# A change to a kernel

A Trainium2 kernel in Tile. Each change is traced through the code before it is run; then its result is given, and at the end why.

## The inputs

From the reference program:

~~~python
D_MODEL = 1024
BATCH = 1
SEQ = 1024
DEPTH = 1
MEM_LEN = 256
MIX_W = 512
N_BRANCH = 3
CONV_K = 3
SB_HEADS = 8
SB_HEAD_DIM = MIX_W // SB_HEADS
SB_BLOCK = 128
RWKV_HEADS = 8
RWKV_HEAD = MIX_W // RWKV_HEADS
DECAY_LORA = 64
ICLR_LORA = 64
GATE_LORA = 128
VRES_LORA = 32
DECAY_SCALE = math.exp(-0.5)
CA_HEADS = 4
CA_HEAD_DIM = D_MODEL // CA_HEADS
FFN_DIM = 2816
FFN_CONV_K = 3
RMS_EPS = 1e-6
GN_EPS = 64e-5
CONV_COLS = 3 * MIX_W
SB_COLS = 3 * MIX_W
GATE_COLS = N_BRANCH * D_MODEL
RWKV_COLS = 3 * MIX_W + DECAY_LORA + ICLR_LORA + GATE_LORA
COMB_COLS = CONV_COLS + SB_COLS + GATE_COLS + RWKV_COLS
OFF_SB = CONV_COLS
OFF_GATE = OFF_SB + SB_COLS
OFF_RWKV = OFF_GATE + GATE_COLS
kernel_name = "hybrid_gated_conv_stickbreak_rwkv7_block"
_drawn_inputs = setup_inputs
def setup_inputs(seed: int = 0) -> dict:
    key = jax.random.key(seed)
    ks = iter(jax.random.split(key, 48))
    def nrm(shape, scale):
        return jax.random.normal(next(ks), shape, jnp.float32) * scale
    def gain(shape):
        return 1.0 + nrm(shape, 0.02)
    L, Lv, D, W, F = DEPTH, DEPTH - 1, D_MODEL, MIX_W, FFN_DIM
    return {
        "x": nrm((BATCH, SEQ, D), 1.0),
        "mem": nrm((BATCH, MEM_LEN, D), 1.0),
        "norm_mix": gain((L, D)),
        "w_comb": nrm((L, D, COMB_COLS), D ** -0.5),
        "conv_w": nrm((L, CONV_K, W), 0.5),
        "mu_rwkv": jax.random.uniform(next(ks), (L, RWKV_COLS), jnp.float32),
        "w0": 0.5 + nrm((L, W), 0.5),
        "w_lora": nrm((L, DECAY_LORA, W), 0.1),
        "a0": nrm((L, W), 0.3),
        "a_lora": nrm((L, ICLR_LORA, W), 0.1),
        "g_lora": nrm((L, GATE_LORA, W), GATE_LORA ** -0.5),
        "k_k": 1.0 + nrm((L, W), 0.1),
        "k_a": 1.0 + nrm((L, W), 0.1),
        "r_k": nrm((L, RWKV_HEADS, RWKV_HEAD), 0.1),
        "lnx_w": gain((L, W)),
        "lnx_b": nrm((L, W), 0.02),
        "w_vres": nrm((Lv, D, VRES_LORA), D ** -0.5),
        "mu_vres": jax.random.uniform(next(ks), (Lv, VRES_LORA), jnp.float32),
        "v0": nrm((Lv, W), 0.3),
        "v_lora": nrm((Lv, VRES_LORA, W), 0.1),
        "branch_proj": nrm((L, N_BRANCH, W, D), W ** -0.5),
        "gate_b": nrm((L, N_BRANCH, D), 0.01),
        "w_mix_out": nrm((L, D, D), D ** -0.5),
        "norm_ca": gain((L, D)),
        "norm_mem": gain((L, D)),
        "ca_wq": nrm((L, D, D), D ** -0.5),
        "ca_wkv": nrm((L, D, 2 * D), D ** -0.5),
        "ca_wo": nrm((L, D, D), D ** -0.5),
        "norm_ffn": gain((L, D)),
        "ffn_up": nrm((L, D, 2 * F), D ** -0.5),
        "ffn_conv_w": nrm((L, FFN_CONV_K, 2 * F), 0.5),
        "ffn_conv_b": nrm((L, 2 * F), 0.02),
        "ffn_down": nrm((L, F, D), F ** -0.5),
        "norm_final": gain((D,)),
    }
def setup_inputs(seed=0):
    import zlib
    import numpy as np
    out = dict(_drawn_inputs(seed))
    spreads = {}
    factors = {'norm_mix': 2.794,
     'k_k': 8.0,
     'lnx_w': 8.0,
     'lnx_b': 8.0,
     'gate_b': 8.0,
     'norm_ca': 8.0,
     'norm_mem': 8.0,
     'norm_ffn': 5.396,
     'ffn_conv_b': 5.024,
     'norm_final': 2.842}
    for name, (base, spread) in spreads.items():
        noise = np.random.default_rng([zlib.crc32(name.encode()), seed]).standard_normal(out[name].shape)
        drawn = base * np.exp(spread * noise) if base else spread * noise
        out[name] = jnp.asarray(drawn.astype(out[name].dtype))
    for name, factor in factors.items():
        out[name] = (out[name] * factor).astype(out[name].dtype)
    return out
~~~

## The kernel

This version passes the check below. Parts that the changes do not touch are left out, as marked.

~~~python
import math
from contextlib import ExitStack
import concourse.bass as bass
import concourse.tile as tile
from concourse import mybir
from concourse.masks import make_identity
F32 = mybir.dt.float32
F32R = mybir.dt.float32r
AF = mybir.ActivationFunctionType
ALU = mybir.AluOpType
PSUM = bass.MemoryType.PSUM
DRAM = bass.MemoryType.DRAM
P = 128
D = 1024
T = 1024
KD = D // P
W = 512
MEM = 256
FF = 2816
NF = FF // P
NT = T // P
DS = math.exp(-0.5)
RMS_EPS = 1e-6
GN_EPS = 64e-5
OFF_SB = 3 * W
OFF_GATE = 6 * W
OFF_RWKV = OFF_GATE + 3 * D
SEG = 256
NSEG = T // SEG
CH = 64
CPS = SEG // CH
RIGHT = "right"
AX = mybir.AxisListType.X
FILL = "ggm" * 12 + "cccc"
FILL_R = 37
FILL_S = 2
MERGE = (0, 2, 1)
POOL_X = (4, 5, 6, 7)
POOL_T = ("t1", "t3", "t4")
AHEAD_TILES = 2
GROUPS = (2, 2, 3, 3, 3, 4, 4)
def hybrid_block(tc, A, out):
    nc = tc.nc
    v_, s_, g_, pe = nc.vector, nc.scalar, nc.gpsimd, nc.tensor
    dma = nc.sync.dma_start
    root = ExitStack()
    def pool(stack, name, bufs=1, space=None, side=None):
        kw = dict(name=name, bufs=bufs)
        if side is not None:
            kw["side"] = side
        if space is not None:
            kw["space"] = space
        if space is not DRAM:
            kw["reuse_waits"] = "tile"
        return stack.enter_context(tc.tile_pool(**kw))
    def f32(ap):
        return ap.bitcast(F32)
    with root:
        const = pool(root, "const")
        pd = pool(root, "pd", 2, PSUM)
        pq = pool(root, "pq", 4, PSUM)
        dram = pool(root, "dram", 1, DRAM)
        def PD():
            return pd.tile([P, 1024], F32, name="pd")
        def PQ():
            return pq.tile([P, 512], F32, name="pq")
        gate_d = dram.tile([3, KD, P, T], F32, name="gate_d")
        y_d = dram.tile([3, P, 4, T], F32, name="y_d")
        AR_d = dram.tile([NSEG, P, 4, CPS, 2, CH], F32, name="AR_d")
        BK_d = dram.tile([NSEG, P, 4, CPS, 2, CH], F32, name="BK_d")
        v_d = dram.tile([P, 4, T], F32, name="v_d")
        bon_d = dram.tile([P, 4, T], F32, name="bon_d")
        g_d = dram.tile([P, 4, T], F32, name="g_d")
        mk_d = dram.tile([P, 8, MEM], F32, name="mk_d")
        h_d = dram.tile([NT, P, D], F32, name="h_d")
        hid_d = dram.tile([NF, P, T], F32, name="hid_d")
        mv_d = dram.tile([P, 2, D], F32, name="mv_d")
        ident = const.tile([P, P], F32, name="ident")
# ... lines 79 to 81 left out
        bm = mcon.tile([P, P], F32, name="bm")
# ... lines 83 to 85 left out
        gm = mcon.tile([P, P], F32, name="gm")
        g_.memset(gm, 1.0)
        for r0 in (0, 64):
            g_.affine_select(out=gm[r0:r0 + 64, 0:64], in_=gm[r0:r0 + 64, 0:64],
                             compare_op=ALU.is_gt, fill=0.0, base=0,
                             pattern=[[1, 64]], channel_multiplier=-1)
            g_.affine_select(out=gm[r0:r0 + 64, 64:128], in_=gm[r0:r0 + 64, 64:128],
                             compare_op=ALU.is_ge, fill=0.0, base=0,
                             pattern=[[1, 64]], channel_multiplier=-1)
        PC = mcon.tile([P, 4, 16], F32, name="PC")
        prm = mcon.tile([P, 78], F32, name="prm")
        prf = const.tile([P, 176], F32, name="prf")
        omm = mcon.tile([P, 14], F32, name="omm")
# ... lines 99 to 101 left out
        OF = {n: o for n, o, _ in prm_src}
        def flat(ap):
            n = len(ap.shape)
            names = " ".join("abcd"[:n])
            return ap.rearrange(f"{names} -> ({names})") if n > 1 else ap
        def params():
            with tc.tile_pool(name="prow", bufs=1, reuse_waits="tile") as pr:
                rows = pr.tile([78, P], F32, name="rows")
                for n, o, r in prm_src:
                    dma(rows[o:o + r, :], flat(A[n]).rearrange("(r p) -> r p", p=P))
                ps = PQ()
                pe.transpose(out=ps[:, 0:78], in_=rows, identity=ident[0:78, 0:78])
                s_.copy(prm, ps[:, 0:78])
                v_.tensor_scalar(omm, prm[:, 0:14], -1.0, 1.0, ALU.mult, ALU.add)
                cw = A["ffn_conv_w"][0]
                for half in range(2):
                    rf = pr.tile([88, P], F32, name=f"rf{half}")
                    if half == 0:
                        dma(rf, cw[0:2].rearrange("k (r p) -> (k r) p", p=P))
                    else:
                        dma(rf[0:44, :], cw[2].rearrange("(r p) -> r p", p=P))
                        dma(rf[44:88, :], A["ffn_conv_b"][0].rearrange("(r p) -> r p", p=P))
                    ps = PQ()
                    pe.transpose(out=ps[:, 0:88], in_=rf, identity=ident[0:88, 0:88])
                    s_.copy(prf[:, half * 88:half * 88 + 88], ps[:, 0:88])
        def col(name, j):
            return prm[:, OF[name] + j:OF[name] + j + 1]
        def bcast_row(pl, ap, name):
            t = pl.tile([P, D], F32, name=name)
            dma(t, ap.to_broadcast([P, D]))
            return t
        def rsqrt(pl, v, n):
            r = pl.tile([P, n], F32, name="rs", bufs=4)
            t = pl.tile([P, n], F32, name="rt", bufs=4)
            s_.activation(t, v, AF.Sqrt)
            v_.reciprocal(r, t)
            v_.tensor_tensor(t, r, r, ALU.mult)
            v_.tensor_tensor(t, t, v, ALU.mult)
            v_.tensor_scalar(t, t, -0.5, 1.5, ALU.mult, ALU.add)
            v_.tensor_tensor(r, r, t, ALU.mult)
            return r
        def rms(pl, xt, junk=None):
            if junk is None:
                junk = pl.tile([P, D], F32, name="junk")
            ss = pl.tile([P, 1], F32, name="ss", bufs=4)
            s_.activation(junk, xt, AF.Square, accum_out=ss)
            v_.tensor_scalar(ss, ss, 1.0 / D, RMS_EPS, ALU.mult, ALU.add)
            return rsqrt(pl, ss, 1)
        def norm_T(pl, xts, gb, hi, lo, ahead=1, on_pool=()):
            ready = []
            for i in range(len(xts) + ahead):
                if i < len(xts):
                    if i in on_pool:
                        xg = pl.tile([P, D], F32, name="xg", bufs=2)
                        g_.tensor_tensor(xg, xts[i], gb, ALU.mult)
                    else:
                        xg = None
                    ready.append((xg, rms(pl, xts[i])))
                if i < ahead:
                    continue
                t = i - ahead
                xg, rs = ready.pop(0)
                xs = pl.tile([P, D], F32, name="xs", bufs=2)
                if xg is None:
                    v_.scalar_tensor_tensor(xs, xts[t], rs, gb, ALU.mult, ALU.mult)
                else:
                    v_.tensor_scalar(xs, xg, rs, None, ALU.mult)
                for b in range(2):
                    ps = PQ()
                    for j in range(4):
                        pe.transpose(out=ps[:, j * P:(j + 1) * P],
                                     in_=xs[:, (4 * b + j) * P:(4 * b + j + 1) * P],
                                     identity=ident)
                    p3 = ps.rearrange("p (j t) -> p j t", j=4)
                    o = (slice(None), slice(4 * b, 4 * b + 4), slice(t * P, (t + 1) * P))
                    s_.copy(hi[o], p3)
                    v_.tensor_tensor(lo[o], p3, f32(hi[o]), ALU.subtract)
        def split_tile(pl, src, shape, lo_e="dve", tag="w", parts=2, rbufs=3):
            lo = pl.tile(shape, F32R, name=tag + "l")
            hi = pl.tile(shape, F32R, name=tag + "h")
            n = shape[1] // parts
            for q in range(parts):
                sl = slice(q * n, (q + 1) * n)
                raw = pl.tile([P, n] + list(shape[2:]), F32, name=tag + "r", bufs=rbufs)
                with tc.high_priority(offset=400):
                    dma(raw, src[:, sl])
                with tc.high_priority(offset=100):
                    s_.copy(hi[:, sl], raw)
                    (v_ if lo_e == "dve" else g_).tensor_tensor(lo[:, sl], raw, f32(hi[:, sl]),
                                                                ALU.subtract)
            return hi, lo
        def dense_fm(ps, wh, wl, xh, xl, nk, kw, half_outer=False):
            def three(k, h):
                o = ps[:, h * 512:(h + 1) * 512]
                pe.matmul(o, wh(k), xh(k, h), start=k == 0, stop=False)
                pe.matmul(o, wh(k), xl(k, h), start=False, stop=False)
                pe.matmul(o, wl(k), xh(k, h), start=False, stop=k == nk - 1)
            if half_outer:
                for h in range(2):
                    for k in range(nk):
                        three(k, h)
            else:
                for k in range(nk):
                    for h in range(2):
# ... lines 206 to 213 left out
        xn_hi = xnp.tile([P, KD, T], F32R, name="xn_hi")
        xn_lo = xnp.tile([P, KD, T], F32R, name="xn_lo")
        w_comb = A["w_comb"][0].rearrange("(k p) c -> p k c", p=P)
        def proj(pl, c0, half_outer=False, **kw):
            wh, wl = split_tile(pl, w_comb[:, :, c0:c0 + P], [P, KD, P], **kw)
            ps = PD()
            dense_fm(ps, lambda k: wh[:, k, :], lambda k: wl[:, k, :],
                     lambda k, h: xn_hi[:, k, h * 512:(h + 1) * 512],
                     lambda k, h: xn_lo[:, k, h * 512:(h + 1) * 512], KD, None, half_outer)
            return ps
        wf = pool(mix, "wf", 2)
        mst = ExitStack()
        mnp = pool(mst, "memn", side=RIGHT)
        mT = mnp.tile([P, KD, MEM], F32R, name="mT_hi")
        mTl = mnp.tile([P, KD, MEM], F32R, name="mT_lo")
        with tc.tile_pool(name="start", bufs=1, reuse_waits="tile") as sp:
            xts = [sp.tile([P, D], F32, name="xt", bufs=8) for _ in range(NT)]
            with tc.high_priority(offset=500):
                for i in range(NT):
                    dma(xts[i], A["x"][0, i * P:(i + 1) * P, :])
# ... lines 234 to 238 left out
            xts = [sp.tile([P, D], F32, name="xt", bufs=8) for _ in range(2)]
# ... lines 240 to 242 left out
        def bcast_T(pl, vals, tag):
            bc = pl.tile([P, T], F32, name=tag).rearrange("p (a b) -> p a b", b=64)
            s_.copy(bc, vals[:, 0:16][:, :, None].to_broadcast([P, 16, 64]))
            return bc
        with ExitStack() as st:
            wp = wf
            kp = pool(st, "kp", 1)
            raw = kp.tile([P, T], F32, name="k")
            lw, gw = raw[:, 0:W], raw[:, W:]
            dma(lw[0:64, :], A["w_lora"][0])
            dma(lw[64:128, :], A["a_lora"][0])
            dma(gw, A["g_lora"][0])
            def stacked(r0, tag):
                hi = kp.tile([P, W], F32R, name=tag + "h")
                lo = kp.tile([P, W], F32R, name=tag + "l")
                src = lw[r0:r0 + 64, :]
                s_.copy(hi[0:64, :], src)
                s_.copy(hi[64:128, :], src)
                s_.mul(lo[64 - r0:128 - r0, :], src, 0.0)
                v_.tensor_tensor(lo[r0:r0 + 64, :], src, f32(hi[r0:r0 + 64, :]), ALU.subtract)
                return hi, lo
            ww, wa = stacked(0, "ww"), stacked(64, "wa")
            gwh = kp.tile([P, W], F32R, name="gwh")
            gwl = kp.tile([P, W], F32R, name="gwl")
            s_.copy(gwh, gw)
            v_.tensor_tensor(gwl, gw, f32(gwh), ALU.subtract)
            bmr = kp.tile([P, P], F32R, name="bmr")
            v_.tensor_copy(bmr, bm)
            rm = kp.tile([P, T], F32, name="rm")
            v_.memset(rm, 1.0)
            v_.memset(rm[:, ::CH], 0.0)
            def shifted(c, idx, tag, bufs=1, half_outer=False):
                ps = proj(wp, OFF_RWKV + c * P, half_outer)
                t = kp.tile([P, T], F32, name=tag, bufs=bufs)
                s_.activation(t, ps, AF.Identity, scale=omm[:, idx:idx + 1])
                v_.scalar_tensor_tensor(t[:, 1:T], ps[:, 0:T - 1], prm[:, idx:idx + 1],
                                        t[:, 1:T], ALU.mult, ALU.add)
                return t
            xl = shifted(12, 12, "r", half_outer=True)
            s_.activation(xl[0:64, :], xl[0:64, :], AF.Tanh)
            xw = kp.tile([P, T], F32R, name="xw")
            xa = kp.tile([P, T], F32R, name="xa")
# ... lines 285 to 290 left out
            xgh = kp.tile([P, T], F32R, name="rkh")
            xgl = kp.tile([P, T], F32R, name="rkl")
            s_.copy(xgh, xg)
            v_.tensor_tensor(xgl, xg, f32(xgh), ALU.subtract)
            def small(use, *terms):
                for h in range(2):
                    tk = slice(h * 512, (h + 1) * 512)
                    ps = PQ()
                    for i, (w, x) in enumerate(terms):
                        pe.matmul(ps, w, x[:, tk], start=i == 0, stop=i == len(terms) - 1)
                    use(tk, ps)
            for p in range(4):
                cs_ = slice(p * P, (p + 1) * P)
                gt = kp.tile([P, T], F32, name="gt", bufs=2)
# ... lines 305 to 307 left out
            for p in range(4):
                cs_ = slice(p * P, (p + 1) * P)
                sg = kp.tile([P, T], F32, name="sg")
                small(lambda t, ps: s_.activation(sg[:, t], ps, AF.Sigmoid, bias=col("w0", p)),
                      (ww[0][:, cs_], xw), (ww[1][:, cs_], xw))
                a = kp.tile([P, T], F32, name="a", bufs=2)
                small(lambda t, ps: s_.activation(a[:, t], ps, AF.Sigmoid, bias=col("a0", p)),
                      (wa[0][:, cs_], xa), (wa[1][:, cs_], xa))
                cs = kp.tile([P, T], F32, name="cs")
# ... lines 317 to 319 left out
                Pt = kp.tile([P, T], F32, name="Pt")
# ... lines 321 to 323 left out
                AR = kp.tile([P, 16, 2, CH], F32, name="AR")
                BK = kp.tile([P, 16, 2, CH], F32, name="BK")
                def c3(t):
                    return t.rearrange("p (c t) -> p c t", t=CH)
                k = shifted(4 + p, 4 + p, "k")
                kkr = kp.tile([P, T], F32, name="kkr")
                s_.activation(kkr, k, AF.Identity, scale=col("k_k", p))
                nv = kp.tile([P, 16], F32, name="nv", bufs=2)
                for hf in range(2):
# ... lines 333 to 337 left out
                    sq = kp.tile([P, 8, 64], F32, name="sq", bufs=2)
                    s_.activation(sq.rearrange("p a t -> p (a t)"), ps, AF.Square)
                    v_.reduce_sum(out=nv[:, 8 * hf:8 * hf + 8], in_=sq, axis=AX)
                nr = kp.tile([P, 16], F32, name="nr", bufs=2)
                s_.activation(nr, nv, AF.Sqrt)
                v_.tensor_scalar(nr, nr, 1e-30, None, ALU.max)
                ni = kp.tile([P, 16], F32, name="ni", bufs=2)
# ... lines 345 to 371 left out
                rk = kp.tile([P, T], F32, name="bc")
                v_.scalar_tensor_tensor(rk, r, col("r_k", p), k, ALU.mult, ALU.mult)
                rkh = kp.tile([P, T], F32R, name="rkh")
                rkl = kp.tile([P, T], F32R, name="rkl")
# ... lines 376 to 379 left out
                bon = kp.tile([P, T], F32, name="gt", bufs=2)
# ... lines 381 to 384 left out
        def conv_tile(j):
            ps = proj(wf, W + j * P, lo_e="pool")
            u = ftp.tile([P, T], F32, name="ft")
# ... lines 388 to 390 left out
            t = ftp.tile([P, T], F32, name="ft")
# ... lines 392 to 399 left out
        def gate_tile(n, j):
            ps = proj(wf, OFF_GATE + n * D + j * P, lo_e="pool")
            t = ftp.tile([P, T], F32, name="ft")
            s_.activation(t, ps, AF.Sigmoid, bias=col("gate_b", n * KD + j))
            dma(gate_d[n, j], t)
        wkv = A["ca_wkv"][0].rearrange("(k p) c -> p k c", p=P)
        def mem_k_tile(c):
            wh, wl = split_tile(wf, wkv[:, :, c * P:(c + 1) * P], [P, KD, P], lo_e="pool")
            ps = PD()
            o = ps[:, 0:MEM]
            for k in range(KD):
                pe.matmul(o, wh[:, k, :], mT[:, k, :], start=k == 0, stop=False)
                pe.matmul(o, wh[:, k, :], mTl[:, k, :], start=False, stop=False)
                pe.matmul(o, wl[:, k, :], mT[:, k, :], start=False, stop=k == KD - 1)
            t = ftp.tile([P, T], F32, name="ft")
            s_.copy(t[:, 0:MEM], o)
            dma(mk_d[:, c, :], t[:, 0:MEM])
        def mem_v_tile(c):
# ... lines 418 to 429 left out
            t = ftp.tile([P, T], F32, name="ft")
# ... lines 431 to 438 left out
        def fill(n):
            for _ in range(min(n, len(fillers))):
                fillers.pop(0)()
        with ExitStack() as st:
            rp = pool(st, "rp", 1)
            S = rp.tile([P, 4, P], F32, name="S", bufs=2)
            v_.memset(S, 0.0)
            def group_norm(yt, t0):
                tk = slice(t0, t0 + P)
                mn = rp.tile([P, 8], F32, name="mn", bufs=2)
# ... lines 449 to 451 left out
                sq = rp.tile([P, 8, 64], F32, name="sqb")
                s_.activation(sq, yt, AF.Square)
                nv = rp.tile([P, 8], F32, name="nv", bufs=2)
# ... lines 455 to 463 left out
                bon = rp.tile([P, 4, P], F32, name="bon")
                dma(bon, bon_d[:, :, tk])
                gt = rp.tile([P, 4, P], F32, name="gt")
                dma(gt, g_d[:, :, tk])
                z = rp.tile([P, 4, P], F32, name="z")
# ... lines 469 to 474 left out
            for s in range(NSEG):
                t0 = s * SEG
                AR = rp.tile([P, 4, CPS, 2, CH], F32, name="ARs")
                dma(AR.rearrange("p a c x t -> p (a c x t)"),
                    AR_d[s].rearrange("p a c x t -> p (a c x t)"))
                BK = rp.tile([P, 4, CPS, 2, CH], F32, name="BKs")
                dma(BK.rearrange("p a c x t -> p (a c x t)"),
                    BK_d[s].rearrange("p a c x t -> p (a c x t)"))
                v3 = rp.tile([P, 4, SEG + CH], F32, name="v3")
# ... lines 484 to 488 left out
                G = rp.tile([P, CPS, 8, P], F32, name="G")
# ... lines 490 to 501 left out
                n_d = dram.tile([2, 32, 32, 32], F32, name=f"n_d{s}")
                y3_d = dram.tile([3, 32, 32, 32], F32, name=f"y3_d{s}")
# ... lines 504 to 507 left out
                N = rp.tile([64, 32, 32], F32, name="slv", bufs=3)
                dma(N.rearrange("s i t -> s (i t)"), n_d.rearrange("b s i t -> (b s) (i t)"))
                Y = rp.tile([64, 32, 32], F32, name="slv", bufs=3)
                g_.memset(Y, 0.0)
                g_.memset(Y.rearrange("s i t -> s (i t)")[:, ::33], 1.0)
                for j in range(31, 0, -1):
                    n = 32 - j
                    tm = rp.tile([64, 256], F32, name="tm", bufs=2)
# ... lines 516 to 519 left out
                YT = rp.tile([32, 32, 32], F32, name="slv", bufs=3)
# ... lines 521 to 523 left out
                Y11T = rp.tile([32, 32, 32], F32, name="slv", bufs=3)
                dma(Y11T, y3_d[2].rearrange("s i t -> i s t"))
                Y22 = rp.tile([32, 32, 32], F32, name="slv", bufs=3)
# ... lines 527 to 531 left out
                Am = rp.tile([32, 32, 32], F32, name="slv", bufs=3)
# ... lines 533 to 548 left out
                for c in range(CPS):
                    BKT = rp.tile([P, 4, P], F32, name="BKT", bufs=2)
# ... lines 551 to 555 left out
                    UV = rp.tile([P, 8, 64], F32, name="UV", bufs=2)
# ... lines 557 to 561 left out
                    PCm = rp.tile([P, 4, P], F32, name="PCm")
# ... lines 563 to 572 left out
                    X = rp.tile([64, 8, 64], F32, name="X", bufs=2)
# ... lines 574 to 584 left out
                    S2 = rp.tile([P, 4, P], F32, name="S", bufs=2)
# ... lines 586 to 594 left out
                    if c % 2 == 0:
                        yt = rp.tile([P, 8, 64], F32, name="yt", bufs=2)
                    r0 = 64 * (c % 2)
                    s_.copy(yt[r0:r0 + 64].rearrange("p a t -> p (a t)"), po[0:64])
                    S = S2
# ... lines 600 to 603 left out
        with ExitStack() as st:
# ... lines 605 to 609 left out
            def branch_y(yp, rpool, tag, n):
                yh = yp.tile([P, 4, T], F32R, name="yh")
                yl = yp.tile([P, 4, T], F32R, name="yl")
                for k in range(4):
                    yr = rpool.tile([P, T], F32, name=tag)
                    dma(yr, y_d[n][:, k, :])
                    s_.copy(yh[:, k, :], yr)
                    v_.tensor_tensor(yl[:, k, :], yr, f32(yh[:, k, :]), ALU.subtract)
                return yh, yl
            def branch(n, j, y, wpool, rpool, tag):
# ... lines 620 to 623 left out
                gt = rpool.tile([P, T], F32, name=tag)
# ... lines 625 to 631 left out
            def sb_proj(p):
                pp = sps[p % 2]
                ps = proj(wp, OFF_SB + 1024 + p * P)
                vf = sp.tile([P, T], F32, name="vf")
                s_.copy(vf, ps)
                vt = pp.tile([P, 8, 2, 2, 64], F32R, name="vt")
# ... lines 638 to 649 left out
                for h in range(2):
                    a0, b0 = 64 * h, 64 - 64 * h
                    t = pp.tile([P, T], F32R, name="ks", bufs=2)
# ... lines 653 to 657 left out
                for h in range(2):
                    a0, b0 = 64 * h, 64 - 64 * h
                    t = pp.tile([P, T], F32R, name="qh", bufs=2)
                    u = pp.tile([P, T], F32R, name="ql", bufs=2)
# ... lines 662 to 667 left out
                return vt, ks, qh, ql
            def scores(i, n, Z, B, qh, ql, ks):
                if n <= 512:
                    cuts = [(0, max(n, 256))]
# ... lines 672 to 692 left out
            def weighted(p, h, m, Zs, vt, yo):
                po = PQ()
                for jj in range(m + 1):
# ... lines 696 to 701 left out
                    ah = sp.tile([P, 512], F32R, name="ah", bufs=3)
                    al = sp.tile([P, 512], F32R, name="al", bufs=3)
# ... lines 704 to 713 left out
                tp = sp.tile([P, 256], F32, name="tp", bufs=2)
# ... lines 715 to 720 left out
            def flush(keep=0):
                while len(late) > keep:
                    weighted(*late.pop(0))
            def sb_att(p, vt, ks, qh, ql):
                yo = sp.tile([P, T], F32, name="yo", bufs=1)
                for h in range(2):
                    for m in range(4):
                        Zs = []
                        for i in (2 * m, 2 * m + 1):
                            Z = sp.tile([P, T], F32, name="Z", bufs=4)
                            B = sp.tile([P, T], F32, name="B", bufs=2)
                            scores(i, P * (i + 1), Z, B, qh[h], ql[h], ks[h])
                            Zs.append(Z)
                        late.append((p, h, m, Zs, vt, yo))
                        flush(1)
# ... lines 736 to 746 left out
            h = [hp.tile([P, D], F32, name=f"h{i}") for i in range(NT)]
# ... lines 748 to 753 left out
            acc = [accp.tile([P, T], F32, name=f"acc{j}") for j in range(KD)]
            yp = pool(mrg, "my", side=RIGHT)
            y = branch_y(yp, ftp, "ft", MERGE[0])
            for j in range(KD):
                ps, gt = branch(MERGE[0], j, y, wf, ftp, "ft")
                v_.tensor_tensor(acc[j], ps, gt, ALU.mult)
        def accumulate(wp, acts, wrows, after=None, rbufs=3, add=True, order=range(NT)):
            ws = [split_tile(wp, r, [P, D], rbufs=rbufs) for r in wrows] if wp else wrows
            n = len(acts)
            for i in order:
                ps = PD()
                tk = slice(i * P, (i + 1) * P)
                for k in range(n):
                    (ah, al), (wh, wl) = acts[k], ws[k]
                    for c in range(2):
                        cs = slice(c * 512, (c + 1) * 512)
                        pe.matmul(ps[:, cs], ah[:, tk], wh[:, cs], start=k == 0, stop=False)
                        pe.matmul(ps[:, cs], ah[:, tk], wl[:, cs], start=False, stop=False)
                    for c in range(2):
                        cs = slice(c * 512, (c + 1) * 512)
                        pe.matmul(ps[:, cs], al[:, tk], wh[:, cs], start=False, stop=k == n - 1)
                if add:
                    v_.tensor_tensor(h[i], ps, h[i], ALU.add)
                else:
                    with tc.high_priority(offset=600):
                        s_.copy(h[i], ps)
                if after is not None:
                    after(i)
        mp = pool(mix, "mg", 4)
        wp = pool(mrg, "wm", 3, side=RIGHT)
# ... lines 784 to 789 left out
        with ExitStack() as st:
# ... lines 791 to 793 left out
            def merged(j):
                ps, gt = branch(n, j, y, wp, mp, "gt")
                v_.tensor_tensor(gt, ps, gt, ALU.mult)
                v_.tensor_tensor(gt, acc[j], gt, ALU.add)
                mh = ap.tile([P, T], F32R, name="mh")
                ml = ap.tile([P, T], F32R, name="ml")
                s_.copy(mh, gt)
                v_.tensor_tensor(ml, gt, f32(mh), ALU.subtract)
                return mh, ml
# ... lines 803 to 811 left out
        with ExitStack() as st:
# ... lines 813 to 815 left out
            hh = hnp.tile([P, KD, T], F32R, name="hn_hi")
            hl = hnp.tile([P, KD, T], F32R, name="hn_lo")
# ... lines 818 to 827 left out
            def q_proj(hd):
                q = []
                for dt in range(2):
                    c = 2 * hd + dt
                    wh, wl = split_tile(wp, wq[:, :, c * P:(c + 1) * P], [P, KD, P], rbufs=1)
                    ps = PD()
                    dense_fm(ps, lambda k: wh[:, k, :], lambda k: wl[:, k, :],
                             lambda k, f: hh[:, k, f * 512:(f + 1) * 512],
                             lambda k, f: hl[:, k, f * 512:(f + 1) * 512], KD, None,
                             half_outer=hd == 0)
                    qh = ap.tile([P, T], F32R, name="qh")
                    ql = ap.tile([P, T], F32R, name="ql")
                    s_.copy(qh, ps)
                    v_.tensor_tensor(ql, ps, f32(qh), ALU.subtract)
                    q.append((qh, ql))
                return q
            def attend(hd, q):
                c2 = slice(2 * hd, 2 * hd + 2)
                kr = cp.tile([P, 2, MEM], F32, name="kvr", bufs=2)
                dma(kr, mk_d[:, c2, :])
                mk = cp.tile([P, 2, MEM], F32R, name="mk_hi", bufs=2)
                mkl = cp.tile([P, 2, MEM], F32R, name="mk_lo", bufs=2)
                s_.copy(mk, kr)
                v_.tensor_tensor(mkl, kr, f32(mk), ALU.subtract)
                vr = cp.tile([P, 2, 256], F32, name="kvr", bufs=2)
                dma(vr, mv_d[:, :, hd * 256:(hd + 1) * 256])
                mv = cp.tile([P, 2, 256], F32R, name="mv_hi", bufs=2)
                mvl = cp.tile([P, 2, 256], F32R, name="mv_lo", bufs=2)
                s_.copy(mv, vr)
                v_.tensor_tensor(mvl, vr, f32(mv), ALU.subtract)
                o = []
                for dt in range(2):
                    oh = op.tile([P, T], F32R, name="oh")
                    ol = op.tile([P, T], F32R, name="ol")
                    o.append((oh, ol))
                def softmax(i2):
                    ps = PQ()
                    e = cp.tile([P, 512], F32, name="e", bufs=2)
                    for x in range(2):
                        tk = slice((2 * i2 + x) * P, (2 * i2 + x + 1) * P)
                        oo = ps[:, x * 256:(x + 1) * 256]
                        for dt in range(2):
                            qh, ql = q[dt]
                            pe.matmul(oo, qh[:, tk], mk[:, dt, :], start=dt == 0, stop=False)
                            pe.matmul(oo, qh[:, tk], mkl[:, dt, :], start=False, stop=False)
                            pe.matmul(oo, ql[:, tk], mk[:, dt, :], start=False, stop=dt == 1)
                    mx = cp.tile([P, 2], F32, name="mx", bufs=4)
                    v_.reduce_max(out=mx, in_=ps.rearrange("p (x m) -> p x m", x=2), axis=AX)
                    v_.tensor_scalar(mx, mx, -1.0 / 16, None, ALU.mult)
                    sm = cp.tile([P, 2], F32, name="sm", bufs=4)
                    for x in range(2):
                        sl = slice(x * 256, (x + 1) * 256)
                        s_.activation(e[:, sl], ps[:, sl], AF.Exp, scale=1.0 / 16,
                                      bias=mx[:, x:x + 1], accum_out=sm[:, x:x + 1])
                    v_.reciprocal(sm, sm)
                    for x in range(2):
                        sl = slice(x * 256, (x + 1) * 256)
                        v_.tensor_scalar(e[:, sl], e[:, sl], sm[:, x:x + 1], None, ALU.mult)
                    return e
                def turn(i2, e, pT):
                    ps = PQ()
                    for m in range(2):
                        for x in range(2):
                            pe.transpose(out=ps[:, m * 256 + x * P:m * 256 + (x + 1) * P],
                                         in_=e[:, x * 256 + m * P:x * 256 + (m + 1) * P],
                                         identity=ident)
                    p3 = ps.rearrange("p (m t) -> p m t", m=2)
                    sl = slice(i2 * 256, (i2 + 1) * 256)
                    s_.copy(pT[0][:, :, sl], p3)
                    v_.tensor_tensor(pT[1][:, :, sl], p3, f32(pT[0][:, :, sl]), ALU.subtract)
                def values(f, pT):
                    for dt in range(2):
                        ps = PQ()
                        dsl = slice(dt * P, (dt + 1) * P)
                        for m in range(2):
                            pe.matmul(ps, mv[:, m, dsl], pT[0][:, m, :], start=m == 0, stop=False)
                            pe.matmul(ps, mv[:, m, dsl], pT[1][:, m, :], start=False, stop=False)
                            pe.matmul(ps, mvl[:, m, dsl], pT[0][:, m, :], start=False, stop=m == 1)
                        oh, ol = o[dt]
                        fs = slice(f * 512, (f + 1) * 512)
                        s_.copy(oh[:, fs], ps)
                        v_.tensor_tensor(ol[:, fs], ps, f32(oh[:, fs]), ALU.subtract)
                e = softmax(0)
                for i2 in range(4):
                    if i2 % 2 == 0:
                        pT = [cp.tile([P, 2, 512], F32R, name=f"pT{x}") for x in range(2)]
                    nxt = softmax(i2 + 1) if i2 < 3 else None
                    turn(i2 % 2, e, pT)
                    e = nxt
# ... lines 917 to 920 left out
            for hd in range(4):
                with tc.high_priority(offset=200):
                    o = attend(hd, q)
                wrows = [A["ca_wo"][0, c * P:(c + 1) * P, :] for c in (2 * hd, 2 * hd + 1)]
                if hd < 3:
                    q = q_proj(hd + 1)
                    accumulate(wo, o, wrows, rbufs=2)
            s3.close()
            fst = ExitStack()
            xc = pool(fst, "xc", side=RIGHT)
            X = {n: [xc.tile([P, 4, 512], F32R, name=f"{n}{x}") for x in range(2)]
                 for n in ("b11", "b21", "b22", "t1", "t2", "t3", "t4")}
            np_ = pool(st, "ffn")
            gb = bcast_row(np_, A["norm_ffn"][0:1, :], "gb")
            def normed(i):
                dma(h_d[i], h[i])
                rs = rms(np_, h[i])
                xs = h[i] if i < 6 else h[i - 6]
                v_.scalar_tensor_tensor(xs, h[i], rs, gb, ALU.mult, ALU.mult)
                return xs
            def put(n, src, q):
                hi, lo = (x[:, :, q * P:(q + 1) * P] for x in X[n])
                s_.copy(hi, src)
                (g_ if n in POOL_T else v_).tensor_tensor(lo, src, f32(hi), ALU.subtract)
            def half(i, b):
                return h[i][:, b * 512:(b + 1) * 512].rearrange("p (j t) -> p j t", j=4)
            def operands(i):
                with tc.high_priority(offset=100):
                    xs = normed(i)
                for b in range(2):
                    ps = PQ()
                    for j in range(4):
                        pe.transpose(out=ps[:, j * P:(j + 1) * P],
# ... lines 954 to 957 left out
                if i % 2 == 0:
                    put("b11", half(i, 0), q)
                    put("b21", half(i, 1), q)
                    return
                b11, b21, b12, b22 = half(i - 1, 0), half(i - 1, 1), half(i, 0), half(i, 1)
                put("b22", b22, q)
                v_.tensor_tensor(b11, b12, b11, ALU.subtract)
                put("t1", b11, q)
                v_.tensor_tensor(b12, b22, b12, ALU.subtract)
                put("t3", b12, q)
                v_.tensor_tensor(b22, b22, b11, ALU.subtract)
                put("t2", b22, q)
                g_.tensor_tensor(b21, b21, b22, ALU.subtract)
                put("t4", b21, q)
            accumulate(wo, o, wrows, after=operands, rbufs=2)
        with fst as st:
            up = A["ffn_up"][0].rearrange("(k p) c -> p k c", p=P)
            wp = pool(st, "wu")
            wpt = [wp.tile([P, 2, 4, P], F32R, name="wp", bufs=10)]
            def raw(kh, c):
                t = wp.tile([P, 4, P], F32, name="raw", bufs=6)
                with tc.high_priority(offset=400):
                    dma(t, up[:, 4 * kh:4 * kh + 4, c * P:(c + 1) * P])
                return t
            def wsum(x, y, op):
                t = wp.tile([P, 4, P], F32, name="ws", bufs=3)
                with tc.high_priority(offset=ahead):
                    g_.tensor_tensor(t, x, y, op)
                return t
            def parts(src):
                t = wpt.pop() if wpt else wp.tile([P, 2, 4, P], F32R, name="wp", bufs=10)
                hi, lo = t[:, 0], t[:, 1]
                with tc.high_priority(offset=ahead):
                    s_.copy(hi, src)
                    v_.tensor_tensor(lo, src, f32(hi), ALU.subtract)
                return hi, lo
            def product(ps, w, n):
                (wh, wl), (xh, xl) = w, X[n]
                for k in range(4):
                    pe.matmul(ps, wh[:, k, :], xh[:, k, :], start=k == 0, stop=False)
                    pe.matmul(ps, wh[:, k, :], xl[:, k, :], start=False, stop=False)
                    pe.matmul(ps, wl[:, k, :], xh[:, k, :], start=False, stop=k == 3)
                return ps
            def blocks(t):
                v = t.rearrange("p (q e t) -> p e q t", e=2, t=P)
                return v[:, 0], v[:, 1]
            def q3(ps):
                return ps.rearrange("p (q t) -> p q t", t=P)
            def conv(t, u, c):
                s_.activation(t, u, AF.Identity, scale=prf[:, 88 + c:89 + c],
                              bias=prf[:, 132 + c:133 + c])
                v_.scalar_tensor_tensor(t[:, 1:T], u[:, 0:T - 1], prf[:, 44 + c:45 + c], t[:, 1:T],
                                        ALU.mult, ALU.add)
                v_.scalar_tensor_tensor(t[:, 2:T], u[:, 0:T - 2], prf[:, c:c + 1], t[:, 2:T],
                                        ALU.mult, ALU.add)
            def plus(o, ps, x):
                v_.tensor_tensor(o, q3(ps), q3(x), ALU.add)
            for f in range(NF):
                e = f % 2
                ahead = 0 if f < AHEAD_TILES else 100
                t0, t1, u0, u1 = h[6 + e], h[2 + e], h[e], h[4 + e]
                (u0e, u0o), (u1e, u1o) = blocks(u0), blocks(u1)
                s1, uu = t0[:, 0:512], t0[:, 512:1024]
                ww, vv = t1[:, 0:512], t1[:, 512:1024]
                a11, a12 = raw(0, f), raw(1, f)
                a21, a22 = raw(0, NF + f), raw(1, NF + f)
                ab = PD()
                pa, pb = ab[:, 0:512], ab[:, 512:1024]
                w11, w12 = parts(a11), parts(a12)
                product(pa, w11, "b11")
                s_.copy(s1, pa)
                plus(u0e, product(pb, w12, "b21"), s1)
                x1 = wsum(a21, a22, ALU.add)
                x2 = wsum(x1, a11, ALU.subtract)
                plus(q3(uu), product(PQ(), parts(x2), "t2"), s1)
                plus(q3(ww), product(PQ(), parts(wsum(a11, a21, ALU.subtract)), "t3"), uu)
                ab = PD()
                pa, pb = ab[:, 0:512], ab[:, 512:1024]
                plus(u1e, product(pa, parts(a22), "t4"), ww)
                ps = product(PQ(), parts(x1), "t1")
                plus(u1o, ps, ww)
                plus(q3(vv), ps, uu)
                plus(u0o, product(pb, parts(wsum(a12, x2, ALU.subtract)), "b22"), vv)
                conv(t0, u0, f)
                s_.activation(t0, t0, AF.Silu)
                conv(t1, u1, NF + f)
                g_.tensor_tensor(t0, t0, t1, ALU.mult)
                dma(hid_d[f], t0)
        with ExitStack() as st:
            hp2 = pool(st, "fin")
            gbf = bcast_row(hp2, A["norm_final"][None, :], "gbf")
            d0 = pool(st, "d0")
            ap = pool(st, "hid", 7)
            wp = pool(st, "wd", 7)
            def final(i):
                ot = hp2.tile([P, D], F32, name="ot", bufs=2)
                v_.scalar_tensor_tensor(ot, h[i], rms(hp2, h[i]), gbf, ALU.mult, ALU.mult)
                dma(out[0, i * P:(i + 1) * P, :], ot)
            def residual(i):
                t = hp2.tile([P, D], F32, name="hr", bufs=3)
                dma(t, h_d[i])
                g_.tensor_tensor(h[i], h[i], t, ALU.add)
            def pair(pl, raw, src, tag):
                hi = pl.tile([P, T], F32R, name=tag + "h")
                lo = pl.tile([P, T], F32R, name=tag + "l")
                with tc.high_priority(offset=400):
                    dma(raw, src)
                with tc.high_priority(offset=100):
                    s_.copy(hi, raw)
                    v_.tensor_tensor(lo, raw, f32(hi), ALU.subtract)
                return hi, lo
            def hidden(f):
                return pair(ap, hp2.tile([P, T], F32, name="t", bufs=3), hid_d[f], "a")
            down = [A["ffn_down"][0, k * P:(k + 1) * P, :] for k in range(NF)]
            accumulate(None, [pair(d0, h[0], hid_d[0], "a")], [pair(d0, h[4], down[0], "w")],
                       add=False, order=(2, 6, 0, 4, 1, 5, 3, 7))
            f = 1
            for gi, gn in enumerate(GROUPS):
                ks = range(f, f + gn)
                f += gn
                accumulate(wp, [hidden(k) for k in ks], [down[k] for k in ks],
                           after=final if f == NF else residual if gi == 0 else None)
_INS = ['x', 'mem', 'norm_mix', 'w_comb', 'conv_w', 'mu_rwkv', 'w0', 'w_lora', 'a0', 'a_lora',
        'g_lora', 'k_k', 'k_a', 'r_k', 'lnx_w', 'lnx_b', 'branch_proj', 'gate_b', 'w_mix_out',
        'norm_ca', 'norm_mem', 'ca_wq', 'ca_wkv', 'ca_wo', 'norm_ffn', 'ffn_up', 'ffn_conv_w',
        'ffn_conv_b', 'ffn_down', 'norm_final']
_OUTS = [((1, T, D), 'float32')]
def kernel(**inputs):
    import numpy as _np
    import concourse.bacc as _bacc
    import concourse.tile as _tile
    from concourse import mybir as _mybir
    from concourse.bass_utils import run_bass_kernel_spmd as _run
    nc = _bacc.Bacc("TRN2", target_bir_lowering=False, num_devices=1)
    arrays, args = {}, {}
    for name in _INS:
        a = _np.ascontiguousarray(inputs[name])
        arrays[f"in_{name}_dram"] = a
        args[name] = nc.dram_tensor(f"in_{name}_dram", a.shape, _mybir.dt.from_np(a.dtype),
                                    kind="ExternalInput").ap()
    outs = [nc.dram_tensor(f"out_{i}_dram", shape, _mybir.dt.from_np(_np.dtype(dtype)),
                           kind="ExternalOutput").ap() for i, (shape, dtype) in enumerate(_OUTS)]
    with _tile.TileContext(nc) as tc:
        hybrid_block(tc, args, outs[0])
    r = _run(nc, [arrays], core_ids=[0])
    return r.results[0]["out_0_dram"]
~~~

## The check

Each version is built for the chip and then run in the instruction-level simulator with its race detector on. The run must end, and the outputs must be finite and agree with the reference within bounds. A version can fail by a data race, a semaphore race, a deadlock, NaN or inf, wrong values, a read of memory that it has not written, or a refusal by the build. The simulator fills memory that was never written with NaN and refuses most reads of bytes that still belong to an earlier tile. Tile gives a tile its slot at its first write; tiles of one tag take their slots in the order in which the code first writes them, while other ready work may be reordered; a deadlock over slots is found when the kernel is built.

## Change 1, to the kernel above

~~~diff
--- before.py
+++ after.py
@@ -38,7 +38,9 @@
 POOL_X = (4, 5, 6, 7)
 POOL_T = ("t1", "t3", "t4")
 AHEAD_TILES = 2
-GROUPS = (2, 2, 3, 3, 3, 4, 4)
+SGROUPS = (2, 3, 4)
+RAWD = 18
+OPD = 7
 def hybrid_block(tc, A, out):
     nc = tc.nc
     v_, s_, g_, pe = nc.vector, nc.scalar, nc.gpsimd, nc.tensor
@@ -1047,36 +1049,129 @@
             hp2 = pool(st, "fin")
             gbf = bcast_row(hp2, A["norm_final"][None, :], "gbf")
             d0 = pool(st, "d0")
-            ap = pool(st, "hid", 7)
-            wp = pool(st, "wd", 7)
+            rp = pool(st, "rawd", RAWD)
+            ap = pool(st, "opd", OPD)
+            down = [A["ffn_down"][0, k * P:(k + 1) * P, :] for k in range(NF)]
             def final(i):
-                ot = hp2.tile([P, D], F32, name="ot", bufs=2)
+                ot = rp.tile([P, D], F32, name="r")
                 v_.scalar_tensor_tensor(ot, h[i], rms(hp2, h[i]), gbf, ALU.mult, ALU.mult)
                 dma(out[0, i * P:(i + 1) * P, :], ot)
             def residual(i):
-                t = hp2.tile([P, D], F32, name="hr", bufs=3)
+                t = rp.tile([P, D], F32, name="r")
                 dma(t, h_d[i])
                 g_.tensor_tensor(h[i], h[i], t, ALU.add)
-            def pair(pl, raw, src, tag):
-                hi = pl.tile([P, T], F32R, name=tag + "h")
-                lo = pl.tile([P, T], F32R, name=tag + "l")
+            def load(src, raw=None):
+                raw = rp.tile([P, T], F32, name="r") if raw is None else raw
                 with tc.high_priority(offset=400):
                     dma(raw, src)
+                return raw
+            def split(hi, lo, src):
                 with tc.high_priority(offset=100):
-                    s_.copy(hi, raw)
-                    v_.tensor_tensor(lo, raw, f32(hi), ALU.subtract)
+                    s_.copy(hi, src)
+                    v_.tensor_tensor(lo, src, f32(hi), ALU.subtract)
                 return hi, lo
-            def hidden(f):
-                return pair(ap, hp2.tile([P, T], F32, name="t", bufs=3), hid_d[f], "a")
-            down = [A["ffn_down"][0, k * P:(k + 1) * P, :] for k in range(NF)]
-            accumulate(None, [pair(d0, h[0], hid_d[0], "a")], [pair(d0, h[4], down[0], "w")],
+            def whole(raw, pl, tag="p", **kw):
+                t = pl.tile([P, 2, T], F32R, name=tag, **kw)
+                return split(t[:, 0], t[:, 1], raw)
+            def sums(f):
+                f2 = NF // 2 + f
+                a1, b1, a2, b2 = load(hid_d[f]), load(down[f]), load(hid_d[f2]), load(down[f2])
+                st1 = rp.tile([P, T], F32, name="r")
+                (a11, a21), (a12, a22), (b11, b12), (b21, b22), (s1, t1) = (
+                    (x[:, 0:512], x[:, 512:1024]) for x in (a1, a2, b1, b2, st1))
+                return a11, a12, a21, a22, b11, b12, b21, b22, s1, t1
+            def operand(a, b):
+                t = ap.tile([P, 4, 512], F32R, name="p")
+                return split(t[:, 0], t[:, 1], a) + split(t[:, 2], t[:, 3], b)
+            def fused(fs):
+                q = [sums(f) for f in fs]
+                def product(ops):
+                    pss = []
+                    for t in range(4):
+                        if t % 4 < 2:
+                            if t == 0:
+                                both = PD()
+                            ps = both[:, t * 512:(t + 1) * 512]
+                        else:
+                            ps = PQ()
+                        tk = slice(t * P, (t + 1) * P)
+                        n = len(ops)
+                        for k, (ah, al, bh, bl) in enumerate(ops):
+                            pe.matmul(ps, ah[:, tk], bh, start=k == 0, stop=False)
+                            pe.matmul(ps, ah[:, tk], bl, start=False, stop=False)
+                            pe.matmul(ps, al[:, tk], bh, start=False, stop=k == n - 1)
+                        yield t, ps
+                def sub(o, x, y):
+                    with tc.high_priority(offset=100):
+                        g_.tensor_tensor(o, x, y, ALU.subtract)
+                L, R = slice(0, 512), slice(512, 1024)
+                ops = []
+                for a11, a12, a21, a22, b11, b12, b21, b22, s1, t1 in q:
+                    ops.append(operand(a11, b11))
+                u = []
+                for t, ps in product(ops):
+                    x = hp2.tile([P, 512], F32, name="u", bufs=4)
+                    s_.copy(x, ps)
+                    u.append(x)
+                    v_.tensor_tensor(h[t][:, L], h[t][:, L], ps, ALU.add)
+                ops = []
+                for a11, a12, a21, a22, b11, b12, b21, b22, s1, t1 in q:
+                    ops.append(operand(a12, b21))
+                    with tc.high_priority(offset=100):
+                        g_.tensor_tensor(s1, a21, a22, ALU.add)
+                    sub(t1, b12, b11)
+                for t, ps in product(ops):
+                    v_.tensor_tensor(h[t][:, L], h[t][:, L], ps, ALU.add)
+                ops = []
+                for a11, a12, a21, a22, b11, b12, b21, b22, s1, t1 in q:
+                    sub(a21, a11, a21)
+                    sub(a11, s1, a11)
+                    sub(b12, b22, b12)
+                    sub(b11, b22, t1)
+                    ops.append(operand(a11, b11))
+                for t, ps in product(ops):
+                    v_.tensor_tensor(u[t], u[t], ps, ALU.add)
+                ops = []
+                for a11, a12, a21, a22, b11, b12, b21, b22, s1, t1 in q:
+                    ops.append(operand(a21, b12))
+                    sub(a12, a12, a11)
+                    sub(b21, b11, b21)
+                for t, ps in product(ops):
+                    x = hp2.tile([P, 512], F32, name="v", bufs=2)
+                    v_.tensor_tensor(x, u[t], ps, ALU.add)
+                    for c in (L, R):
+                        g_.tensor_tensor(h[4 + t][:, c], h[4 + t][:, c], x, ALU.add)
+                ops = []
+                for a11, a12, a21, a22, b11, b12, b21, b22, s1, t1 in q:
+                    ops.append(operand(s1, t1))
+                for t, ps in product(ops):
+                    v_.tensor_tensor(u[t], u[t], ps, ALU.add)
+                    v_.tensor_tensor(h[4 + t][:, R], h[4 + t][:, R], ps, ALU.add)
+                    g_.tensor_tensor(h[t][:, R], h[t][:, R], u[t], ALU.add)
+                ops = []
+                for a11, a12, a21, a22, b11, b12, b21, b22, s1, t1 in q:
+                    ops.append(operand(a12, b22))
+                for t, ps in product(ops):
+                    v_.tensor_tensor(h[t][:, R], h[t][:, R], ps, ALU.add)
+                ops = []
+                for a11, a12, a21, a22, b11, b12, b21, b22, s1, t1 in q:
+                    ops.append(operand(a22, b21))
+                for t, ps in product(ops):
+                    v_.tensor_tensor(h[4 + t][:, L], h[4 + t][:, L], ps, ALU.subtract)
+            def direct(fs, **kw):
+                accumulate(None, [whole(load(hid_d[f]), ap) for f in fs],
+                           [whole(load(down[f]), ap) for f in fs], **kw)
+            n2 = NF // 2
+            accumulate(None, [whole(load(hid_d[0], h[0]), d0, "a")],
+                       [whole(load(down[0], h[4]), d0, "w")],
                        add=False, order=(2, 6, 0, 4, 1, 5, 3, 7))
+            direct([n2], after=residual)
             f = 1
-            for gi, gn in enumerate(GROUPS):
-                ks = range(f, f + gn)
+            for gn in SGROUPS:
+                fused(range(f, f + gn))
                 f += gn
-                accumulate(wp, [hidden(k) for k in ks], [down[k] for k in ks],
-                           after=final if f == NF else residual if gi == 0 else None)
+            last = [x for k in range(f, n2) for x in (k, n2 + k)]
+            direct(last, after=final)
 _INS = ['x', 'mem', 'norm_mix', 'w_comb', 'conv_w', 'mu_rwkv', 'w0', 'w_lora', 'a0', 'a_lora',
         'g_lora', 'k_k', 'k_a', 'r_k', 'lnx_w', 'lnx_b', 'branch_proj', 'gate_b', 'w_mix_out',
         'norm_ca', 'norm_mem', 'ca_wq', 'ca_wkv', 'ca_wo', 'norm_ffn', 'ffn_up', 'ffn_conv_w',
~~~

### Trace

1. The diff in order.
 - Constants: `GROUPS` becomes `SGROUPS = (2, 3, 4)`, `RAWD = 18`, `OPD = 7`.
 - Pools: `hid`/`wd` are replaced by `rawd` (18 buffers) and `opd` (7 buffers).
 - `final` and `residual` move to tag `r` of `rawd`, [P, 1024] F32, 4 KiB a slot.
 - `load`, `split`, `whole` replace `pair`/`hidden`. `whole` allocates tag `p` ([P, 2, T], 8 KiB), or `a`/`w` in `d0`.
 - `sums` allocates five `r` tiles per f: `a1, b1, a2, b2` and `st1`. `operand` allocates `p` as [P, 4, 512], also 8 KiB.
 - `fused` makes seven products per group, with tags `u` (4) and `v` (2) in `hp2`, one `PD` and two `PQ` per product.
 - The driver: k-tile 0, then `direct([11])`, three fused groups, then `direct(last)`.

2. Space. New: `rawd` 18 x 4 = 72 KiB, `opd` 7 x 8 = 56, `d0` 16, `hp2` gbf 4 + junk 4 + u 8 + v 4 = 20; together 164 KiB. Old: `hid` 56, `wd` 56 plus 6 raw, `d0` 16, `hp2` 40; together 174 KiB. The total shrinks, so space closes.

3. Index coverage. `n2 = 11`. Tile 0 goes first and tile 11 in `direct([n2])`. With f = 1 the groups take f = 1-2, 3-5, 6-9, each with f + 11, that is 12-13, 14-16, 17-20. Then f = 10, so `last = [10, 21]`. All 22 tiles appear exactly once.

4. Is the algebra right? With A's rows the tokens and B's columns the outputs, `s1 = a21 + a22`, `t1 = b12 - b11`; then `a21 := a11 - a21`, `a11 := s1 - a11`, `b12 := b22 - b12`, `b11 := b22 - t1`, later `a12 := a12 - a11`, `b21 := b11 - b21`. This is the seven-product Winograd form. `u` = P1, then + P6; x = u + P7 goes to both halves of `h[4 + t]`; u + P5 goes to `h[t]` right and P5 to `h[4 + t]` right; a12·b22 is added to `h[t]` right; a22·b21 is subtracted from `h[4 + t]` left. `h[t]` left gets P1 + P2. All four quadrants come out correct. The overwrites follow reads of the old value in program order (a12 and b21 are split in stage 2 before being overwritten in stage 4), so Tile's dependencies order them. Values close.

5. PSUM. For t = 0, 1 the slices `both[:, 0:512]` and `both[:, 512:1024]` are 2 KiB each, one bank apiece; t = 2, 3 take `PQ` tiles. Each group starts with `start=k == 0` over its own bank, so one group's `first_mm` does not clear another's bits, the hazard the Trainium skill's PSUM page describes. `PD` has 2 buffers and `PQ` 4, and each is drained by Vector or Scalar; GpSimd only touches `h`, `x` and `u`, which are SBUF, as that page requires. This closes.

6. Could `u` or `v` slots block? A fused call writes four `u` tiles, last read in stage 5; the next call's `u[0]` follows that in code order. `v` has two slots and each x is read by the GpSimd adds at once. This closes.

7. Slots of tag `r`, first groups. `direct([11])` writes 2 `r` tiles, freed after their splits; `residual` writes 8, each freed after its add. Group gn = 2: `sums` allocates 10 tiles but `st1` is first written only in stage 2 by `g_.tensor_tensor(s1, a21, a22, ALU.add)`. Peak need: 8 + 2 = 10 of 18. Group gn = 3: 12 + 3 = 15 of 18. Both fit once earlier tiles drain; any excess is prefetch of later loads, which come later in tag order.

8. Group gn = 4: 16 loads (64 KiB) occupy 16 slots. Then four `st1` tiles are first written in stage 2: q0 takes slot 17, q1 takes slot 18, and q2 and q3 need slots from somewhere. Question: does any of the 16 raw tiles end before `st1` of q3 is written?
 - `a1` of q0: its half `a21` is rewritten in stage 3 and read by stage 4's `operand(a21, b12)`; `a11` is read by stage 4's `sub(a12, a12, a11)`.
 - `b1` of q0: `b12` is read by the same stage-4 operand, and `b11` by `sub(b21, b11, b21)`.
 - `a2`: `a12` is read in stage 6, `a22` in stage 7.
 - `b2`: `b22` is read in stage 6, `b21` in stage 7.
 - `st1` of q0 is read by stage 5's `operand(s1, t1)`.
 So the earliest release of any tile follows the stage-4 operand of q0.

9. Can the stage-4 operand of q0 run early, before q2's `st1` exists, since other ready work may be reordered? `operand` makes `t = ap.tile([P, 4, 512], F32R, name="p")`, one shared tag. First writes of one tag keep code order. Stage 4's q0 tile comes after the stage-3 tiles of q0, q1, q2 and q3. The stage-3 tile of q2 is first written from `a11` after `sub(a11, s1, a11)`, which reads `s1` of q2, the tile with no slot. So stage 4 for q0 waits on stage 3 for q2.

10. The cycle: `st1` of q2 needs an `r` slot; the first `r` slot comes free after stage 4's q0 operand; that operand's `p` tile comes after stage 3's `p` tile of q2; that one needs `s1` of q2. No earlier tile can donate a slot: previous group's tiles are all gone in the best case, and the 16 loads precede the `st1` writes in tag order. 20 tiles are needed at once against `RAWD = 18`. The priority offsets only reorder ready work, and do not supply slots.

11. Remaining places. `p` slots: a stage of gn = 4 takes 4 of 7, and its tiles end with that stage's matmuls, so stage n + 1 proceeds; this adds no further cycle. `direct(last)` needs 4 `p` tiles and 4 raw tiles, and `final` takes `r` tiles that drain by DMA. `load(down[0], h[4])` writes `h[4]` before its output write in `accumulate`, as dependencies require.

12. Weighing: arithmetic, space and banks close. The slot cycle in the third fused group holds on every schedule that keeps tag order, and would be found while the kernel is being built, before any value could be compared. The expected result is a deadlock over the `rawd` slots.

Verdict before the run: it deadlocks (chance of passing: 6 in 100).

### Result

The version deadlocked.

~~~text
DeadlockException: Deadlock detected!
Tile r_17913 (needed by I-18025, InstTensorTensor from kernel.py::1121) is waiting for a slot of tag 'r' (without tag= or offset=, a tile's tag is its name) of pool 'rawd' (bufs=18); all of that tag's slots are held by r_17887, r_17889, r_17891, r_17893, r_17895, r_17896, r_17898, r_17900, r_17902, r_17904, r_17905, r_17907, r_17909, r_17911, r_17914, r_17916, r_17918, r_17920.
If the tiles on a line above must be live at the same time, raise bufs= for their tag or give some of them another tag.
  line 1195, in kernel: with _tile.TileContext(nc) as tc:
~~~

## Trying a fix

Steps 8 to 10 found this fault. `r_17913` is the third f's `st1` in the group of four. The 18 holders are its 16 loads plus `r_17895` and `r_17904`, the first two `st1` tiles. The group needs 20 slots, and `RAWD` must supply them.

~~~diff
--- before.py
+++ after.py
@@ -40,5 +40,5 @@
 AHEAD_TILES = 2
 SGROUPS = (2, 3, 4)
-RAWD = 18
+RAWD = 20
 OPD = 7
 def hybrid_block(tc, A, out):
~~~

Twenty slots hold the 16 loads and four `st1` tiles, so stage 3 can finish and stage 4 can begin releasing tiles. Groups of two and three need 10 and 15. The pools grow by 8 KiB, from 164 to 172 KiB, still under the 174 KiB of the passing version. The slack is zero, but earlier tiles need nothing later in order to end. A hidden value error or race remains the lesser risk. Chance of passing: 87 in 100.

The patched version passed the check.

The pass confirms that 20 slots let the group of four finish and that no second fault lay behind the deadlock; the patched version was not run on a chip. The patch cures the fault: it keeps all three groups and adds no order. It gives up 8 KiB a partition and leaves no spare slot for prefetch while the last group holds 20. A tag of its own for `st1` was another place to mend.

## Why change 1 failed

The rule comes from the check's text: a tag's slots go out at first write, in code order, so a tile that must be written before any holder can end needs a slot beyond theirs. Before the change, each raw tile `t` that `hidden` gave to `pair` was read only by its own `s_.copy` and subtraction, so three slots could turn over; no such tile waited for a later f.

On a chip. The build stops while the instructions are being ordered, so no program exists and nothing reaches a chip.

The trace in hindsight. Steps 8 to 10 decided it: 16 loads held, two `st1` tiles fitting and the third with no slot. One remark in step 5 is too narrow: GpSimd touches more than `h`, `x` and `u`, since `sub` and the `s1` add also run there on the raw and `st1` tiles; those are in SBUF too, so the step's conclusion about PSUM stands. The patched version's pass settles the algebra of step 4 and the PSUM plan of step 5 for the simulator, and shows that the pools fit at 172 KiB. The first result also settles the question of step 9, whether reordering could run a stage-4 operand early: it could not.

To carry over. When a change batches work into groups that share a slot tag, count for the largest group every tile first written before any tile of that group can end, including scratch tiles first written later than the loads, and follow the shared operand tag's order to see whether a release can come sooner.
